# A change to a kernel

A Trainium2 kernel in raw Bass. Each change is traced through the code before it is run; then its result is given, and at the end why.

## The inputs

From the reference program:

~~~python
D_MODEL = 1024
BATCH = 1
SEQ = 256
DEPTH = 2
HEAD_DIM = 64
FOX_HEADS = 6
DIL_KV_HEADS = 4
DIL_PATTERNS = ((128, 1), (512, 4), (2048, 16))
DIL_Q_HEADS = DIL_KV_HEADS * len(DIL_PATTERNS)
MOBA_HEADS = 6
MOBA_BLOCK = 256
MOBA_TOPK = 3
Q_BLOCK = 128
ROPE_THETA = 500000.0
ROPE_DIM = HEAD_DIM // 4
N_BRANCH = 3
D_FF = -(-(8 * D_MODEL) // (3 * 256)) * 256
LN_EPS = 1e-5
DN_ALPHA = (2 * DEPTH) ** 0.25
DN_BETA = (8 * DEPTH) ** -0.25
IN_SIZES = (FOX_HEADS * HEAD_DIM, FOX_HEADS * HEAD_DIM, FOX_HEADS * HEAD_DIM, FOX_HEADS,
            DIL_Q_HEADS * HEAD_DIM, DIL_KV_HEADS * HEAD_DIM, DIL_KV_HEADS * HEAD_DIM,
            MOBA_HEADS * HEAD_DIM, MOBA_HEADS * HEAD_DIM, MOBA_HEADS * HEAD_DIM,
            N_BRANCH * D_MODEL)
D_IN = sum(IN_SIZES)
kernel_name = 'hybrid_fox_dilated_moba_deepnorm'
_drawn_inputs = setup_inputs
def setup_inputs(seed: int = 0) -> dict:
    key = jax.random.key(seed)
    ks = jax.random.split(key, 20)
    f32 = jnp.float32
    in_scales = (1.0, 1.0, DN_BETA, 0.1, 1.0, 1.0, DN_BETA, 1.0, 1.0, DN_BETA, 1.0)
    col_scale = jnp.concatenate([jnp.full((n,), sc, f32) for n, sc in zip(IN_SIZES, in_scales)])
    wa = FOX_HEADS * HEAD_DIM
    wb = DIL_KV_HEADS * HEAD_DIM
    wc = MOBA_HEADS * HEAD_DIM
    nrm = lambda k, shp: jax.random.normal(k, shp, f32)
    return {
        'x': nrm(ks[0], (BATCH, SEQ, D_MODEL)),
        'ln_in_g': 1.0 + 0.02 * nrm(ks[1], (D_MODEL,)),
        'ln_in_b': 0.02 * nrm(ks[2], (D_MODEL,)),
        'w_in': nrm(ks[3], (DEPTH, D_MODEL, D_IN)) * D_MODEL ** -0.5 * col_scale,
        'b_f': jax.random.uniform(ks[4], (DEPTH, FOX_HEADS), f32, 2.0, 6.0),
        'w_pa': nrm(ks[5], (DEPTH, wa, D_MODEL)) * wa ** -0.5,
        'w_pb': nrm(ks[6], (DEPTH, wb, D_MODEL)) * wb ** -0.5,
        'w_pc': nrm(ks[7], (DEPTH, wc, D_MODEL)) * wc ** -0.5,
        'w_o': nrm(ks[8], (DEPTH, D_MODEL, D_MODEL)) * D_MODEL ** -0.5 * DN_BETA,
        'ln1_g': 1.0 + 0.02 * nrm(ks[9], (DEPTH, D_MODEL)),
        'ln1_b': 0.02 * nrm(ks[10], (DEPTH, D_MODEL)),
        'w_gate': nrm(ks[11], (DEPTH, D_MODEL, D_FF)) * D_MODEL ** -0.5,
        'w_up': nrm(ks[12], (DEPTH, D_MODEL, D_FF)) * D_MODEL ** -0.5,
        'w_down': nrm(ks[13], (DEPTH, D_FF, D_MODEL)) * D_FF ** -0.5 * DN_BETA,
        'ln2_g': 1.0 + 0.02 * nrm(ks[14], (DEPTH, D_MODEL)),
        'ln2_b': 0.02 * nrm(ks[15], (DEPTH, D_MODEL)),
    }
def setup_inputs(seed=0):
    import zlib
    import numpy as np
    out = dict(_drawn_inputs(seed))
    spreads = {}
    factors = {'b_f': 32.824}
    for name, (base, spread) in spreads.items():
        noise = np.random.default_rng([zlib.crc32(name.encode()), seed]).standard_normal(out[name].shape)
        drawn = base * np.exp(spread * noise) if base else spread * noise
        out[name] = __import__('jax').numpy.asarray(drawn.astype(out[name].dtype))
    for name, factor in factors.items():
        out[name] = (out[name] * factor).astype(out[name].dtype)
    return out
~~~

## The kernel

This version passes the check below. Parts that the changes do not touch are left out, as marked.

~~~python
import math
from contextlib import ExitStack
import concourse.bass as bass
from concourse import mybir
F32 = mybir.dt.float32
F32R = mybir.dt.float32r
I32 = mybir.dt.int32
ALU = mybir.AluOpType
ACT = mybir.ActivationFunctionType
P = 128
D_MODEL, SEQ, DEPTH = 1024, 256, 2
HEAD_DIM, ROPE_HALF = 64, 8
ROPE_THETA = 500000.0
FOX_HEADS, DIL_KV_HEADS, MOBA_HEADS = 6, 4, 6
DIL_PATTERNS = ((128, 1), (512, 4), (2048, 16))
GROUPS = len(DIL_PATTERNS)
D_FF = 2816
LN_EPS = 1e-5
ALPHA = (2 * DEPTH) ** 0.25
SCALE = HEAD_DIM ** -0.5
TT = SEQ // P
KT = D_MODEL // P
NW = 512
D_IN = 6662
GATE0 = D_IN - 3 * D_MODEL
BIG = 1e30
# ... lines 27 to 38 left out
BRANCH_HEADS = [FOX_HEADS, DIL_KV_HEADS, MOBA_HEADS]
K_PAIR = [3, 6, 3]
HI_SLOTS, RAW_SLOTS = 5, 3
PAIRS = [h // 2 for h in BRANCH_HEADS]
# ... lines 43 to 54 stand in the diff
    out = {}
    order = []
    def piece(name, transfers, nk, cols):
        out[name] = (transfers, nk, cols)
        order.append(name)
    for c, (c0, width, _) in enumerate(QKV):
        if layer == 0 and c == 0:
            continue
        for half in range(2):
            piece(("qkv", c, half), [(rows(w["w_in"], 4 * half, 4, c0, width), 0, width)], 4, width)
    for b, name in enumerate(("w_pa", "w_pb", "w_pc")):
        for n in range(2):
            for half in range(2):
                c0 = GATE0 + b * D_MODEL + n * NW
# ... lines 69 to 71 left out
    for half in range(2):
# ... lines 73 to 75 left out
        for half in range(2):
# ... lines 77 to 90 left out
class Counts:
    def __init__(self):
        self.n = {}
    def next(self, key):
        self.n[key] = self.n.get(key, 0) + 1
        return self.n[key]
def write_plan(orders, base):
    plan = []
    count = Counts()
    gu_use = [0]
    def bank(b):
        return b, count.next(("bank", b))
    spare = [7, 6]
# ... lines 104 to 111 left out
        use = aux_bank()
# ... lines 113 to 166 left out
    def scale(t, *halves):
# ... lines 168 to 170 left out
        for nh in halves:
# ... lines 172 to 194 left out
    def turn_rows(t, *parts):
        for k0, nk, *other in parts:
            use = other[0] if other else aux_bank()
            turned.update({("first", t, k): use for k in range(k0, k0 + nk)})
            plan.append(("turn_rows", t, k0, nk, use))
    def split_rows(t):
        plan.append(("split_rows", t))
# ... lines 202 to 213 stand in the diff
        at = {name: base[layer] + n for n, name in enumerate(order)}
        g0 = 3 * layer
        units = [(b, p, t) for b in range(3) for p in range(PAIRS[b]) for t in range(TT)]
        stage_of = {}
# ... lines 218 to 221 left out
        def tick():
            k = tick_at[0]
            tick_at[0] += 1
            if 0 <= k - 1 < len(units):
                if stage_of[k - 1]["b"] == 1:
                    plan.append(("sum", stage_of[k - 1]))
                else:
                    weigh(stage_of[k - 1])
# ... lines 230 to 239 stand in the diff
                joint = b != 1
                banks = stage_of[k - 1]["s"] if joint and t else [bank(4), bank(5)]
                stage_of[k] = dict(b=b, p=p, t=t, s=banks, u=u, w=(t + 1) * P, off=(t + 1) * P if joint else 0,
# ... lines 243 to 250 left out
        def half_tick():
            k = tick_at[0] - 1
            if 0 <= k - 1 < len(units) and stage_of[k - 1]["b"] == 1:
                weigh(stage_of[k - 1])
                free_hi()
# ... lines 256 to 261 stand in the diff
                d = stage_of[k]
                d["o"] = aux_bank()
                plan.append(("values", d, g0 + d["b"], count.next("values")))
                for t in range(TT):
                    y_turned[d["b"], t] = d["o"]
# ... lines 267 to 329 left out
        if layer == 0:
            def first_mm(t, quarter, use, blocks=(0, 1)):
# ... lines 332 to 373 left out
        for c in range(2, len(QKV)):
            if c == 4:
                spare.append(3)
                dense[0] = 2
# ... lines 378 to 383 stand in the diff
                    qkv(c, t, (half,), use[t], t == TT - 1, c > 2)
            if c == 2:
                plan.append(("forget", layer, use[TT - 1]))
# ... lines 387 to 495 left out
        for t in range(TT):
# ... lines 497 to 502 left out
            if t and layer < DEPTH - 1:
                turn_x(0, 1)
            statistics({t: down_use[t]}, 1)
# ... lines 506 to 512 stand in the diff
    layer, second = (j - 1) // 2, (j - 1) % 2
    name = "ln2" if second else "ln1"
    return d[name + "_g"][layer], d[name + "_b"][layer]
def trunk(nc, d):
    orders, pieces, base = [], [], []
    for layer in range(DEPTH):
        order, table = layer_pieces(layer, d)
# ... lines 520 to 522 left out
    PLAN = write_plan(orders, base)
    with ExitStack() as ctx:
        def sb(name, shape, dtype=F32):
            return ctx.enter_context(nc.sbuf_tensor(name, shape, dtype))
        def sem(name):
            return ctx.enter_context(nc.semaphore(name))
        bank = [ctx.enter_context(nc.psum_tensor(f"bank{b}", [P, 512], F32)) for b in range(8)]
        raw = [sb(f"raw{s}", [P, 2048]) for s in range(RAW_SLOTS)]
        w_hi = [sb(f"w_hi{s}", [P, 2048], F32R) for s in range(HI_SLOTS)]
        w_lo = [sb(f"w_lo{s}", [P, 2048], F32R) for s in range(HI_SLOTS)]
        x = [sb(f"x{t}", [P, D_MODEL]) for t in range(TT)]
        act_parts = sb("act_parts", [P, KT, 2, SEQ], F32R)
        hi = {"act": act_parts[:, :, 0, :], "y": sb("y_hi", [P, 6, SEQ], F32R)}
        lo = {"act": act_parts[:, :, 1, :], "y": sb("y_lo", [P, 6, SEQ], F32R)}
# ... lines 537 to 543 stand in the diff
        prob = [[both_probs[t][:, e, :] for e in range(2)] for t in range(TT)]
        gain_bias = shared[:, 0:2 * D_MODEL].rearrange("p (a n) -> p a n", a=2)
        prob_t_squares = sb("prob_t_squares", [P, D_MODEL])
        prob_t = prob_t_squares[:, 0:6 * P].rearrange("p (a n) -> p a n", a=3)
        squares_out = prob_t_squares[:, :]
        act_fns = sb("act_fns", [P, 2048])
        act_fn = [act_fns[:, s * 512:(s + 1) * 512] for s in range(4)]
# ... lines 551 to 557 stand in the diff
        denom = sb("denom", [P, 8])
        rdenom = sb("rdenom", [P, 8])
# ... lines 560 to 570 left out
        mean_var = sb("mean_var", [P, TT, 2])
# ... lines 572 to 574 left out
        half_var = sb("half_var", [P, TT])
        rstd = sb("rstd", [P, TT])
        newton = sb("newton", [P, TT])
        row_sum = sb("row_sum", [P, TT, 2])
# ... lines 579 to 582 left out
        def table(width):
            nonlocal col
# ... lines 585 to 594 stand in the diff
        sin = table(TT * ROPE_HALF).rearrange("p (t i) -> p t i", t=TT)
        raw_full = [sem(f"raw_full{s}") for s in range(RAW_SLOTS)]
        first_loaded = [sem(f"first_loaded{q}") for q in range(QUARTERS)]
        first_split = sem("first_split")
        first_hi = sem("first_hi")
# ... lines 600 to 607 stand in the diff
        lo_done = sem("lo_done")
        piece_used = sem("piece_used")
# ... lines 610 to 619 left out
        x_ready = sem("x_ready")
# ... lines 621 to 624 left out
        squares_ready = sem("squares_ready")
        root_ready = sem("root_ready")
# ... lines 627 to 633 stand in the diff
        log_ready = sem("log_ready")
        logf_ready = sem("logf_ready")
# ... lines 636 to 641 left out
        dve_own = sem("dve_own")
# ... lines 643 to 647 left out
        for i, (transfers, _, _) in enumerate(pieces):
            so_far[slot_of(i, RAW_SLOTS)] += 16 * len(transfers)
            raw_count.append((raw_full[slot_of(i, RAW_SLOTS)], so_far[slot_of(i, RAW_SLOTS)]))
        def weights(ring, i, n_rows):
            _, nk, cols = pieces[i]
# ... lines 653 to 655 left out
        def source(src, buf, k, t):
            if src == "x":
                return x[t][:, k * P:(k + 1) * P]
            if src == "merged":
                return merged[t][:, k * P:(k + 1) * P]
# ... lines 661 to 679 stand in the diff
                    half = slice(nh * NW, (nh + 1) * NW)
                    sp.dma_start(x[t][:, half], d["x"][t * P:(t + 1) * P, half]).then_inc(x_loaded[t][nh], 16)
# ... lines 682 to 688 stand in the diff
            load_x(1, 0, 1)
            load_first(2)
            load_first(3)
            norms, put_off = TT, None
            for step in PLAN:
                if step[0] == "hi":
# ... lines 695 to 702 stand in the diff
                                     d["b_f"].rearrange("l h -> (l h)").partition_broadcast(P)
                                     ).then_inc(tables_loaded, 16)
                    if i >= RAW_SLOTS:
                        wait_lo(sp, i - RAW_SLOTS)
# ... lines 707 to 712 stand in the diff
                            load_gain_bias(norms // TT)
                            put_off = None
# ... lines 715 to 721 left out
            for t in range(TT):
                for nh in range(2):
                    sp.wait_ge(x_ready, 2 * (TT * 2 * DEPTH + t) + nh + 1)
                    sp.dma_start(d["out"][t * P:(t + 1) * P, nh * NW:(nh + 1) * NW],
                                 x[t][:, nh * NW:(nh + 1) * NW]).then_inc(out_done, 16)
            sp.wait_ge(out_done, 16 * TT * 2)
        @block.gpsimd
        def _(pool):
            own = 0
            def link(ins):
                nonlocal own
                own += 1
                ins.then_inc(pool_own, 1)
                pool.wait_ge(pool_own, own)
# ... lines 736 to 741 left out
            for step in PLAN:
                if step[0] in ("spread", "sum") and not tables_known:
                    pool.wait_ge(tables_loaded, 48)
                    tables_known = True
                if step[0] == "spread" and step[6] is not None and step[6]["rope"]:
# ... lines 747 to 756 left out
                    pool.wait_ge(drained[b], n)
                    link(pool.tensor_tensor(rc, v, c4, ALU.mult))
                    link(pool.tensor_tensor(rs, v, s4, ALU.mult))
# ... lines 760 to 769 stand in the diff
                    pool.tensor_tensor(rstd[:, t:t + 1], var_eps[:, t:t + 1], exponent[:, :],
                                       ALU.pow).then_inc(first_root, 1)
# ... lines 772 to 779 left out
                elif step[0] == "sum":
# ... lines 781 to 784 left out
                    pool.tensor_tensor(pr[:, :, 0:w], pr[:, :, 0:w], pr[:, :, 2 * w:3 * w],
                                       ALU.add).then_inc(summed, 1)
        @block.scalar
        def _(act):
            own = 0
            def link(ins):
                nonlocal own
                own += 1
# ... lines 793 to 799 stand in the diff
                kind = step[0]
                if kind == "hi":
                    i = step[1]
                    act.wait_ge(*raw_count[i])
                    if i >= HI_SLOTS:
                        how, r = step[2]
                        if how == "filled":
                            act.wait_ge(filled[r[0]], r[1])
                        else:
                            act.wait_ge(piece_used, r)
                    act.copy(weights(w_hi, i, HI_SLOTS), weights(raw, i, RAW_SLOTS)).then_inc(hi_done, 1)
                elif kind == "turn":
                    _, src, buf, k0, nk, t, dst, dk, (b, n), _, idx = step
                    act.wait_ge(filled[b], n)
                    act.copy(hi[dst][:, dk:dk + nk, t * P:(t + 1) * P],
                             group_view(bank[b], nk, P)).then_inc(turn_hi, 1)
# ... lines 816 to 843 left out
                elif kind == "forget":
                    _, layer, _ = step
# ... lines 846 to 858 left out
                elif kind == "scores" and not (step[1]["b"] == 1 and step[1]["t"]) or kind == "late_exp":
                    u = step[1]
                    for e, (b, n) in enumerate(u["s2"] or u["s"]):
# ... lines 862 to 865 left out
                        else:
                            act.wait_ge(drained[b], n)
                        act.activation(pr, pr, ACT.Exp, bias=neg_max[:, slot:slot + 1], scale=-1.0,
                                       accum_out=denom[:, slot:slot + 1]).then_inc(exp_done, 1)
                elif kind == "turn_p":
                    u = step[1]
                    b, n = u["pt"]
                    act.wait_ge(filled[b], n)
                    if u["values_of"] is not None:
# ... lines 875 to 881 stand in the diff
                        act.wait_ge(summed, u["sum_n"])
                    act.wait_ge(inverse_done, u["weigh_n"])
# ... lines 884 to 888 left out
                elif kind == "values":
                    _, u, _, _ = step
                    b, n = u["o"]
                    act.wait_ge(filled[b], n)
                    act.copy(hi["y"][:, Y_SLOTS[u["b"]][u["p"]], :], bank[b][:, 0:SEQ]).then_inc(y_hi_done, 1)
                elif kind == "gate":
                    _, nh, t, (b, n), last_merge = step
                    act.wait_ge(filled[b], n)
                    if last_merge is not None:
                        act.wait_ge(merge_done, last_merge)
                    act.activation(act_fn[2 * nh + t][:, :], bank[b][:, :], ACT.Tanh, scale=0.5).then_inc(drained[b], 1)
                elif kind == "first_norm" and step[1] == 0:
# ... lines 901 to 903 left out
                    act.activation(rstd[:, 0:1], mean_var[:, 0, 1:2], ACT.Abs_reciprocal_sqrt,
                                   bias=eps[:, :]).then_inc(first_root, 1)
# ... lines 906 to 912 stand in the diff
                        act.wait_ge(drained[b], n)
                    act.copy(hi["act"][:, :, t * P:(t + 1) * P], group_view(merged[t], KT, P)).then_inc(first_hi, 1)
                elif kind == "statistics":
                    for t, _ in step[1]:
# ... lines 917 to 920 left out
                        if step[3] == 2 * DEPTH:
                            act.wait_ge(squares_ready, means)
                            act.activation(rstd[:, t:t + 1], square_sum[:, t:t + 1], ACT.Abs_reciprocal_sqrt, bias=eps[:, :],
                                           scale=1.0 / D_MODEL).then_inc(root_ready, 1)
                elif kind == "hidden":
                    _, c, t, (b, n), _ = step
                    act.wait_ge(filled[b], n)
# ... lines 928 to 940 left out
        def _(dve):
            own = 0
            def mark(ins):
                nonlocal own
                own += 1
                ins.then_inc(dve_own, 1)
            def settle():
                dve.wait_ge(dve_own, own)
            means = 0
            def link(ins):
                mark(ins)
                settle()
            for step in PLAN:
                kind = step[0]
                if kind == "lo":
                    i, parts = step[1], step[2]
# ... lines 957 to 977 left out
                elif kind == "forget":
# ... lines 979 to 989 left out
                    dve.tensor_scalar(neg_logf[:, :, :], neg_logf[:, :, :], -1.0 / SCALE, None,
                                      ALU.mult).then_inc(logf_ready, 1)
                    dve.wait_ge(logf_hi_done, layer + 1)
                    at_heads = [m[:, :, :].rearrange("p t (q c) -> p t q c", q=4)[:, :, :, 0:FOX_HEADS]
                                for m in (logf_lo, logf_hi)]
                    dve.tensor_tensor(at_heads[0], neg_logf[:, :, :].unsqueeze(2).broadcast_to([P, TT, 4, FOX_HEADS]),
                                      at_heads[1].bitcast(F32), ALU.subtract).then_inc(logf_lo_done, 1)
                elif kind == "forget_sum":
                    _, layer, (b, n) = step
                    dve.wait_ge(cum_hi_done, layer + 1)
                    for r in (32, 96):
                        ins = dve.tensor_tensor(cum_row[r:r + 32, :], bank[b][r:r + 32, 0:P + SEQ],
                                                cum_row[r:r + 32, :].bitcast(F32), ALU.subtract)
# ... lines 1003 to 1008 stand in the diff
                        masks = [prob[t][e][:, 0:w] for e in range(2)]
                        for e, (b, n) in enumerate(u["s"]):
                            dve.wait_ge(filled[b], n)
                            mark(dve.tensor_tensor(masks[e], bank[b][:, 0:P], causal[:, k0:SEQ], ALU.add))
                        settle()
                    for e, (b, n) in enumerate(u["s"]):
# ... lines 1015 to 1017 left out
                        dve.wait_ge(filled[b], n)
                        if u["rows_free"] is not None:
                            dve.wait_ge(filled[u["rows_free"][0]], u["rows_free"][1])
# ... lines 1021 to 1046 left out
                elif kind == "values":
                    _, u, _, y_n = step
# ... lines 1049 to 1066 left out
                elif kind == "hidden_turned":
                    _, c, j, uses, idx, turned_n = step
# ... lines 1069 to 1082 left out
                elif kind == "hidden":
# ... lines 1084 to 1086 left out
                    dve.tensor_tensor(a[:, 256:512], a[:, 0:256], bank[b][:, 256:512],
                                      ALU.mult).then_inc(drained[b], 1)
                elif kind == "statistics":
                    _, uses, times, j = step
                    for t, src in uses:
                        for nh in range(2):
                            xh = x[t][:, nh * NW:(nh + 1) * NW]
                            b, n = src[nh]
                            dve.wait_ge(filled[b], n)
                            dve.scalar_tensor_tensor(out=xh, in0=xh, scalar=times * ALPHA, in1=bank[b][:, :],
                                                     op0=ALU.mult, op1=ALU.add,
                                                     accum_out=row_sum[:, t, nh:nh + 1]).then_inc(drained[b], 1)
                        for b, n in src:
                            dve.wait_ge(drained[b], n)
                        dve.tensor_scalar(neg_mean[:, t:t + 1], row_sum[:, t, 0:1], row_sum[:, t, 1:2], -1.0 / D_MODEL,
# ... lines 1102 to 1108 stand in the diff
                                                          scalar=neg_mean[:, t:t + 1], in1=gain_bias[:, 0, half],
                                                          op0=ALU.add, op1=ALU.mult))
                        dve.wait_ge(squares_ready, means)
# ... lines 1112 to 1114 left out
                        dve.wait_ge(root_ready, means)
                        link(dve.scalar_tensor_tensor(out=newton[:, t:t + 1], in0=rstd[:, t:t + 1],
                                                      scalar=half_var[:, t:t + 1], in1=rstd[:, t:t + 1],
# ... lines 1118 to 1131 stand in the diff
                        mark(dve.bn_stats(stats[:, t, nh, :], x[t][:, nh * NW:(nh + 1) * NW]))
                    settle()
                    if t:
                        link(dve.bn_aggr(mean_var[:, t, :], stats[:, t, :, :]))
                        dve.tensor_scalar(var_eps[:, one], mean_var[:, t, 1:2], LN_EPS, None,
                                          ALU.add).then_inc(first_var, 1)
# ... lines 1138 to 1183 stand in the diff
                    dve.tensor_tensor(lo["act"][:, :, t * P:(t + 1) * P], group_view(merged[t], KT, P),
                                      hi["act"][:, :, t * P:(t + 1) * P].bitcast(F32),
                                      ALU.subtract).then_inc(first_split, 1)
                elif kind == "scale":
                    _, t, idx, nh = step
                    half = slice(nh * NW, (nh + 1) * NW)
                    dve.scalar_tensor_tensor(out=x[t][:, half], in0=merged[t][:, half], scalar=rstd[:, t:t + 1],
                                             in1=gain_bias[:, 1, half], op0=ALU.mult, op1=ALU.add).then_inc(x_ready, 1)
                    if nh:
                        dve.wait_ge(x_ready, 2 * idx)
        @block.tensor
        def _(pe):
            def take(use):
                b, n = use
                if n > 1:
                    pe.wait_ge(drained[b], n - 1)
                return bank[b], filled[b]
            cum_use = {}
            pe.wait_ge(logf_zeroed, 2)
            for step in PLAN:
                kind = step[0]
                if kind == "warm":
# ... lines 1206 to 1227 stand in the diff
                        pe.wait_ge(x_ready, 2 * t + k0 // 4 + 1)
                    out, done = take(use)
                    for k in range(nk):
                        ins = pe.transpose(out[:, k * P:(k + 1) * P], source("x", 0, k0 + k, t), ident)
                    ins.then_inc(done, 1)
                elif kind == "first_mm":
                    _, t, q, use, rows = step
                    pe.wait_ge(first_loaded[q], 16)
                    for k in rows:
                        at_k = 2 * q + k
                        if at_k == 0:
                            take(use)
                        pe.wait_ge(drained[rows[k][0]], rows[k][1])
# ... lines 1241 to 1244 left out
                if kind == "mm":
                    _, i, t, (lhs, slots), outs, frees, (lb, ln), full = step
                    _, nk, cols = pieces[i]
# ... lines 1248 to 1255 left out
                    for o, (use, c0, width, start, stop) in enumerate(outs):
                        for k, at_k in enumerate(slots):
                            xh = hi[lhs][:, at_k, t * P:(t + 1) * P]
# ... lines 1259 to 1267 left out
                elif kind == "mm_turned":
                    _, i, j, half, use, ready = step
# ... lines 1270 to 1280 left out
                    for long in lengths:
                        begins = half == 0 and long
                        ends = half == 1 and long == lengths[1]
                        for part, k, cols in blocks:
                            out, at_k = bank[use[part][0]], ACT_SLOTS[half][k]
# ... lines 1286 to 1356 left out
                elif kind in ("scores", "scores2"):
                    u, g = step[1], step[2]
                    pair, t, w = u["p"], u["t"], u["w"]
# ... lines 1360 to 1376 left out
                elif kind == "turn_p":
                    u = step[1]
                    pe.wait_ge(weighed, u["weigh_n"])
                    out, done = take(u["pt"])
                    for j in range(u["t"] + 1):
                        for e in range(2):
                            c0 = (2 * j + e) * P
                            ins = pe.transpose(out[:, c0:c0 + P], prob[u["t"]][e][:, j * P:(j + 1) * P], ident)
                    ins.then_inc(done, 1)
                elif kind == "values":
                    _, u, g, _ = step
                    pb_, pn = u["pt"]
                    pe.wait_ge(drained[pb_], pn)
                    out, done = take(u["o"])
                    for j in range(TT):
# ... lines 1392 to 1398 stand in the diff
    import numpy as np
# ... lines 1400 to 1406 stand in the diff
    dil = [np.where((back >= 0) & (back % dil == 0) & (back // dil <= window // dil), 0.0, -BIG).astype(f32)
           for window, dil in DIL_PATTERNS]
    freq = np.power(f32(ROPE_THETA), -np.arange(ROPE_HALF, dtype=f32) * f32(2.0) / f32(2 * ROPE_HALF)).astype(f32)
# ... lines 1410 to 1416 stand in the diff
def kernel(**inputs):
    import numpy as np
    import concourse.bacc as bacc
# ... lines 1420 to 1422 left out
    for name in _INS:
        a = np.ascontiguousarray(inputs[name])
        if name == "x":
            a = a.reshape(SEQ, D_MODEL)
# ... lines 1427 to 1434 stand in the diff
    trunk(nc, d)
    r = run_bass_kernel_spmd(nc, [arrays], core_ids=[0])
    return r.results[0]["out"].reshape(1, SEQ, D_MODEL)
~~~

## The check

Each version is built for the chip and then run in the instruction-level simulator with its race detector on. The run must end, and the outputs must be finite and agree with the reference within bounds. A version can fail by a data race, a semaphore race, a deadlock, NaN or inf, wrong values, a read of memory that it has not written, or a refusal by the build. The simulator fills memory that was never written with NaN and refuses most reads of bytes that still belong to an earlier tile.

## Change 1, to the kernel above

~~~diff
--- before.py
+++ after.py
@@ -43,12 +43,13 @@
 ACT_SLOTS = [[0, 1, 2, 3], [4, 5, 6, 7]]
 Y_SLOTS = [[0, 1, 2], [3, 4], [5, 0, 1]]
 HELD = 3
-WARM = 8
-SPREAD_ORDER = [(0, 0, 0), (0, 1, 0), (0, 0, 1), (0, 1, 1), (1, 0, 0), (1, 0, 1), (1, 1, 0), (1, 1, 1)]
+WARM = 20
 QUARTERS = 4
 STAGES = 2
 FFN_CHUNKS = D_FF // 256
 TURNED = 2
+OTHER_PROB_T = [PAIRS[0] - 1, sum(PAIRS) - 1]
+LATE_VALUES = [q * TT - 1 for q in OTHER_PROB_T]
 def layer_pieces(layer, w):
     def rows(m, k0, nk, c0, width):
         return m[layer, k0 * P:(k0 + nk) * P, c0:c0 + width].rearrange("(k p) n -> p k n", p=P)
@@ -202,12 +203,10 @@
         turned[t, 0] = turned[t, 1] = ("rows", t + 1)
     norm[0] = TT
     norm_n.update({t: t + 1 for t in range(TT)})
-    spread_rows = [[bank(2 + 2 * a + j) for j in range(2)] for a in range(2)]
     plan.append(("warm", WARM))
-    plan.append(("spread_rows", spread_rows))
-    plan.append(("first_norm", 0, spread_rows))
+    plan.append(("first_norm", 0))
     turn_rows(0, (0, 1), (1, 1, bank(1)))
-    plan.append(("first_norm", 1, spread_rows))
+    plan.append(("first_norm", 1))
     staged = [0]
     events = []
     for layer, order in enumerate(orders):
@@ -230,10 +229,16 @@
             if 0 <= k - 2 < len(units):
                 d = stage_of[k - 2]
                 d["pt"] = aux_bank()
-                d["values_of"] = stage_of[k - 3] if d["t"] == 0 and k >= 3 else None
+                pair = (k - 2) // TT
+                before = [q for q in range(pair) if q not in OTHER_PROB_T]
+                d["values_of"] = (stage_of[before[-1] * TT + TT - 1]
+                                  if d["t"] == 0 and before and pair not in OTHER_PROB_T else None)
                 d["last"] = k - 2 == len(units) - 1
                 plan.append(("turn_p", d))
-            value_products(k - 3)
+            if k - 3 == len(units) - 1:
+                value_products(k - 3 - TT)
+            if k - 3 not in LATE_VALUES:
+                value_products(k - 3)
             if k < len(units):
                 b, p, t = units[k]
                 u = layer * len(units) + k
@@ -256,6 +261,7 @@
             if 0 <= k < len(units) and stage_of[k]["s2"] is not None:
                 plan.append(("late_exp", stage_of[k]))
             if k - 2 == PAIRS[0] * TT - 1:
+                value_products(k - 2 - TT)
                 value_products(k - 2)
         def value_products(k):
             if 0 <= k < len(units) and stage_of[k]["t"] == TT - 1 and "o" not in stage_of[k]:
@@ -378,6 +384,8 @@
             use = [dense_bank() if c > 3 else bank(2 * (c % 2) + t) for t in range(TT)]
             for half in range(2):
                 for t in range(TT):
+                    if (layer, c, half, t) == (0, 2, 1, 0):
+                        plan.append(("complete_rows",))
                     if (c, half, t) in ((2, 1, TT - 1), (3, 1, 0)):
                         attending[0] = True
                         hi_held[0] = c == 3
@@ -506,7 +514,8 @@
             if t == 0 or layer == DEPTH - 1:
                 scale(t, 0, 1)
     return plan
-TABLE_COLS = P + SEQ + GROUPS * SEQ + 2 * TT * ROPE_HALF
+TABLE_COLS = SEQ + GROUPS * SEQ + 2 * TT * ROPE_HALF
+FIRST_COLS = P + 2 * KT
 def norm_params(d, j):
     if j == 0:
         return d["ln_in_g"], d["ln_in_b"]
@@ -537,7 +546,8 @@
         values = [sb(f"values{s}", [P, TT, 384]) for s in range(2)]
         qk_parts = [sb(f"qk_parts{s}", [P, 8, 2, SEQ], F32R) for s in range(2)]
         qk_lo, qk_hi = [[parts[:, :, j, :] for parts in qk_parts] for j in range(2)]
-        stage = [sb(f"stage{s}", [P, 512]) for s in range(STAGES)]
+        stages = sb("stages", [P, STAGES * 512])
+        stage = [stages[:, s * 512:(s + 1) * 512] for s in range(STAGES)]
         shared = sb("shared", [P, 2 * GROUPS * (P + SEQ)])
         both_probs = [shared[:, 0:2 * GROUPS * P].rearrange("p (e k) -> p e k", e=2),
                       shared[:, 2 * GROUPS * P:].rearrange("p (e k) -> p e k", e=2)]
@@ -551,7 +561,13 @@
         first_raw = [(shared, act_fns)[q // 2][:, (q % 2) * 1024:(q % 2 + 1) * 1024].rearrange("p (k n) -> p k n", k=2)
                      for q in range(QUARTERS)]
         merged = [sb(f"merged{t}", [P, D_MODEL]) for t in range(TT)]
-        tables = sb("tables", [P, TABLE_COLS])
+        tables = sb("tables", [P, FIRST_COLS + TABLE_COLS])
+        def prob_t_of(u):
+            pair = u["u"] // TT % sum(PAIRS)
+            for other, place in zip(OTHER_PROB_T, (merged[0], stages)):
+                if pair == other:
+                    return place[:, 0:6 * P].rearrange("p (a n) -> p a n", a=3)
+            return prob_t
         cum_row = sb("cum_row", [P, P + SEQ], F32R)
         pick = sb("pick", [P, FOX_HEADS], F32R)
         neg_max = sb("neg_max", [P, 8])
@@ -585,10 +601,8 @@
             col += width
             return tables[:, col - width:col]
         ident = table(P)
+        gain_cols, bias_cols = table(KT), table(KT)
         upper, pick_table = squares_out[:, 0:SEQ], squares_out[:, SEQ:SEQ + FOX_HEADS]
-        norm_rows = squares_out[0:4, 288:288 + NW + 4]
-        rows_hi, rows_lo = w_hi[HI_SLOTS - 1][:, 0:NW], w_lo[HI_SLOTS - 1][:, 0:NW]
-        row_pick = w_hi[HI_SLOTS - 1][:, NW:NW + 4]
         causal = table(SEQ)
         dil_mask = table(GROUPS * SEQ).rearrange("p (g k) -> p g k", g=GROUPS)
         cos = table(TT * ROPE_HALF).rearrange("p (t i) -> p t i", t=TT)
@@ -600,8 +614,7 @@
         first_var = sem("first_var")
         first_root = sem("first_root")
         first_quarter = sem("first_quarter")
-        rows_hi_done = sem("rows_hi_done")
-        rows_lo_done = sem("rows_lo_done")
+        rows_complete = sem("rows_complete")
         filled = [sem(f"filled{b}") for b in range(8)]
         drained = [sem(f"drained{b}") for b in range(8)]
         hi_done = sem("hi_done")
@@ -627,7 +640,6 @@
         x_loaded = [[sem(f"x_loaded{t}_{nh}") for nh in range(2)] for t in range(TT)]
         gb_loaded = sem("gb_loaded")
         ident_loaded = sem("ident_loaded")
-        norms_loaded = sem("norms_loaded")
         eps_ready = sem("eps_ready")
         tables_loaded = sem("tables_loaded")
         neg_abs_ready = sem("neg_abs_ready")
@@ -661,19 +673,22 @@
             return act_fn[2 * buf + t][:, 256 + k * P:256 + (k + 1) * P]
         def group_view(ap, groups, width):
             return ap[:, 0:groups * width].rearrange("p (g k) -> p g k", g=groups)
+        first_chunk = next(step[3] for step in PLAN if step[0] == "first_mm" and step[1:3] == (TT - 1, QUARTERS - 1))
         first_turns = [[step[4] for step in PLAN if step[0] == "turn_rows" and step[1] == t] for t in range(TT)]
         block = ctx.enter_context(nc.Block())
         @block.sync
         def _(sp):
+            def broadcast_gain_bias(j):
+                g, b = norm_params(d, j)
+                sp.dma_start(gain_bias[:, 0, :], g.partition_broadcast(P)).then_inc(gb_loaded, 16)
+                sp.dma_start(gain_bias[:, 1, :], b.partition_broadcast(P)).then_inc(gb_loaded, 16)
             def load_gain_bias(j):
-                g, b = norm_params(d, j)
                 if j % 2:
                     b_pt, n_pt = last_probs
                     sp.wait_ge(filled[b_pt], n_pt)
                 else:
                     sp.wait_ge(x_ready, 2 * TT * j)
-                sp.dma_start(gain_bias[:, 0, :], g.partition_broadcast(P)).then_inc(gb_loaded, 16)
-                sp.dma_start(gain_bias[:, 1, :], b.partition_broadcast(P)).then_inc(gb_loaded, 16)
+                broadcast_gain_bias(j)
             last_probs = None
             def load_x(t, *halves):
                 for nh in halves:
@@ -682,7 +697,6 @@
             def load_first(q):
                 src = d["w_in"][0, 2 * q * P:2 * (q + 1) * P, 0:NW].rearrange("(k p) n -> p k n", p=P)
                 sp.dma_start(first_raw[q], src).then_inc(first_loaded[q], 16)
-            sp.dma_start(norm_rows, d["norms"]).then_inc(norms_loaded, 16)
             load_x(0, 1)
             load_first(0)
             load_first(1)
@@ -695,8 +709,7 @@
                     i = step[1]
                     transfers, nk, cols = pieces[i]
                     if i == RAW_SLOTS:
-                        sp.dma_start(tables[:, P:], d["tables"][:, P:TABLE_COLS]).then_inc(tables_loaded, 16)
-                        sp.wait_ge(rows_lo_done, 1)
+                        sp.dma_start(tables[:, FIRST_COLS:], d["tables"][:, 0:TABLE_COLS]).then_inc(tables_loaded, 16)
                         sp.dma_start(squares_out[:, 0:SEQ + FOX_HEADS], d["tables"][:, TABLE_COLS:]
                                      ).then_inc(tables_loaded, 16)
                         sp.dma_start(f_bias[:, :, :].rearrange("p l h -> p (l h)"),
@@ -707,6 +720,9 @@
                     dst = weights(raw, i, RAW_SLOTS).rearrange("p (k n) -> p k n", k=nk)
                     for src, c0, width in transfers:
                         sp.dma_start(dst[:, :, c0:c0 + width], src).then_inc(raw_count[i][0], 16)
+                    if i == 2 * RAW_SLOTS - 1:
+                        sp.wait_ge(filled[first_chunk[0]], first_chunk[1])
+                        broadcast_gain_bias(0)
                     if put_off is not None:
                         put_off -= 1
                         if put_off == 0:
@@ -760,10 +776,13 @@
                     link(pool.tensor_tensor(v[:, :, 0, :], rc[:, :, 0, :], rs[:, :, 1, :], ALU.subtract))
                     pool.tensor_tensor(v[:, :, 1, :], rc[:, :, 1, :], rs[:, :, 0, :], ALU.add).then_inc(roped, 1)
                     pool.wait_ge(roped, ev["rope_n"])
-                elif step[0] == "spread_rows":
-                    pool.wait_ge(rows_hi_done, 1)
-                    pool.tensor_tensor(rows_lo[0:4, :], norm_rows[:, 0:NW], rows_hi[0:4, :].bitcast(F32),
-                                       ALU.subtract).then_inc(rows_lo_done, 1)
+                elif step[0] == "complete_rows":
+                    pool.wait_ge(gb_loaded, 32)
+                    for t in range(TT):
+                        for b, n in first_turns[t]:
+                            pool.wait_ge(drained[b], n)
+                        link(pool.tensor_tensor(x[t][:, :], x[t][:, :], gain_bias[:, 0, :], ALU.mult))
+                        pool.tensor_tensor(x[t][:, :], x[t][:, :], gain_bias[:, 1, :], ALU.add).then_inc(rows_complete, 1)
                 elif step[0] == "first_norm" and step[1]:
                     t = step[1]
                     pool.wait_ge(first_var, t + 1)
@@ -793,7 +812,7 @@
                 ins.then_inc(act_own, 1)
                 act.wait_ge(act_own, own)
             act.dma_start(x[0][:, 0:NW], d["x"][0:P, 0:NW]).then_inc(x_loaded[0][0], 16)
-            act.dma_start(tables[:, 0:P], d["tables"][:, 0:P]).then_inc(ident_loaded, 16)
+            act.dma_start(tables[:, 0:FIRST_COLS], d["norms"]).then_inc(ident_loaded, 16)
             means = 0
             last_turned = max(step[5] for step in PLAN if step[0] == "hidden_turned")
             for step in PLAN:
@@ -875,7 +894,7 @@
                         vb, vn = u["values_of"]["o"]
                         act.wait_ge(filled[vb], vn)
                     t = u["t"]
-                    act.copy(prob_t[:, t:2 * t + 1, :], group_view(bank[b], t + 1, 2 * P)).then_inc(drained[b], 1)
+                    act.copy(prob_t_of(u)[:, t:2 * t + 1, :], group_view(bank[b], t + 1, 2 * P)).then_inc(drained[b], 1)
                 elif kind == "weigh":
                     u = step[1]
                     if u["b"] == 1:
@@ -906,7 +925,13 @@
                 elif kind == "turn_rows":
                     _, t, k0, nk, (b, n) = step
                     act.wait_ge(filled[b], n)
-                    act.copy(merged[t][:, k0 * P:(k0 + nk) * P], bank[b][:, 0:nk * P]).then_inc(drained[b], 1)
+                    act.wait_ge(ident_loaded, 16)
+                    for k in range(nk):
+                        at_k = k0 + k
+                        ins = act.activation(merged[t][:, at_k * P:(at_k + 1) * P], bank[b][:, k * P:(k + 1) * P],
+                                             ACT.Identity, scale=gain_cols[:, at_k:at_k + 1],
+                                             bias=bias_cols[:, at_k:at_k + 1])
+                    ins.then_inc(drained[b], 1)
                 elif kind == "split_rows":
                     t = step[1]
                     for b, n in first_turns[t]:
@@ -1003,6 +1028,8 @@
                     ins.then_inc(drained[b], 1)
                 elif kind == "scores":
                     u = step[1]
+                    if u["u"] == 0:
+                        dve.wait_ge(rows_complete, TT)
                     t, w, k0 = u["t"], u["w"], SEQ - u["w"]
                     masks = [causal[:, k0:SEQ]] * 2
                     if u["first_n"]:
@@ -1102,7 +1129,7 @@
                                           ALU.add, ALU.mult).then_inc(mean_ready, 1)
                         means += 1
                         dve.wait_ge(mean_ready, means)
-                        dve.wait_ge(gb_loaded, 32 * j)
+                        dve.wait_ge(gb_loaded, 32 * (j + 1))
                         for nh in range(2):
                             half = slice(nh * NW, (nh + 1) * NW)
                             mark(dve.scalar_tensor_tensor(out=merged[t][:, half], in0=x[t][:, half],
@@ -1118,14 +1145,8 @@
                                                       op0=ALU.mult, op1=ALU.mult))
                         link(dve.scalar_tensor_tensor(out=rstd[:, t:t + 1], in0=newton[:, t:t + 1], scalar=1.5,
                                                       in1=rstd[:, t:t + 1], op0=ALU.add, op1=ALU.mult))
-                elif kind == "spread_rows":
-                    mark(dve.memset(w_hi[HI_SLOTS - 1][:, 0:NW + 4].bitcast(F32), 0.0))
-                    mark(dve.memset(rows_lo.bitcast(F32), 0.0))
-                    settle()
-                    dve.wait_ge(norms_loaded, 16)
-                    dve.tensor_copy(w_hi[HI_SLOTS - 1][0:4, 0:NW + 4], norm_rows).then_inc(rows_hi_done, 1)
                 elif kind == "first_norm":
-                    _, t, (gain, bias) = step
+                    t = step[1]
                     one = slice(t, t + 1)
                     for nh in range(2):
                         dve.wait_ge(x_loaded[t][nh], 16)
@@ -1138,46 +1159,24 @@
                     else:
                         dve.bn_aggr(mean_var[:, t, :], stats[:, t, :, :]).then_inc(first_var, 1)
                         dve.wait_ge(first_var, 1)
-                    mark(dve.tensor_scalar(half_var[:, one], mean_var[:, t, 1:2], LN_EPS, -0.5, ALU.add, ALU.mult))
-                    def centre(nh, c0, c1):
-                        b, n = gain[nh]
-                        dve.wait_ge(filled[b], n)
-                        xh = x[t][:, nh * NW + c0:nh * NW + c1]
-                        return dve.scalar_tensor_tensor(out=xh, in0=xh, scalar=mean_var[:, t, 0:1], in1=bank[b][:, c0:c1],
-                                                        op0=ALU.subtract, op1=ALU.mult)
-                    def complete(nh, c0, c1):
-                        b, n = bias[nh]
-                        dve.wait_ge(filled[b], n)
-                        xh = x[t][:, nh * NW + c0:nh * NW + c1]
-                        return dve.scalar_tensor_tensor(out=xh, in0=xh, scalar=rstd[:, one], in1=bank[b][:, c0:c1],
-                                                        op0=ALU.mult, op1=ALU.add)
+                    link(dve.tensor_scalar(half_var[:, one], mean_var[:, t, 1:2], LN_EPS, -0.5, ALU.add, ALU.mult))
+                    def normalise(c0, c1):
+                        return dve.tensor_scalar(x[t][:, c0:c1], x[t][:, c0:c1], mean_var[:, t, 0:1], rstd[:, one],
+                                                 ALU.subtract, ALU.mult)
                     def correct_root():
                         dve.wait_ge(first_root, t + 1)
                         link(dve.scalar_tensor_tensor(out=newton[:, one], in0=rstd[:, one], scalar=half_var[:, one],
                                                       in1=rstd[:, one], op0=ALU.mult, op1=ALU.mult))
                         link(dve.scalar_tensor_tensor(out=rstd[:, one], in0=newton[:, one], scalar=1.5,
                                                       in1=rstd[:, one], op0=ALU.add, op1=ALU.mult))
-                    if t:
-                        for nh in range(2):
-                            b, n = gain[nh]
-                            centre(nh, 0, NW).then_inc(drained[b], 1)
-                            dve.wait_ge(drained[b], n)
-                            if nh == 0:
-                                settle()
-                                correct_root()
-                            complete(nh, 0, NW).then_inc(x_ready, 1)
-                    else:
-                        link(centre(0, 0, 2 * P))
-                        correct_root()
-                        complete(0, 0, 2 * P).then_inc(first_quarter, 1)
-                        link(centre(0, 2 * P, NW))
-                        complete(0, 2 * P, NW).then_inc(x_ready, 1)
-                        link(centre(1, 0, NW))
-                        complete(1, 0, NW).then_inc(x_ready, 1)
+                    correct_root()
+                    done = 0
+                    if t == 0:
+                        done = 2 * P
+                        normalise(0, done).then_inc(first_quarter, 1)
+                    normalise(done, NW).then_inc(x_ready, 1)
+                    normalise(NW, D_MODEL).then_inc(x_ready, 1)
                     dve.wait_ge(x_ready, 2 * (t + 1))
-                    if t:
-                        for spare, (b, n) in zip((row_sum[:, 0, 0:1], row_sum[:, 0, 1:2]), bias):
-                            dve.memset(spare, 0.0).then_inc(drained[b], 1)
                 elif kind == "split_rows":
                     t = step[1]
                     dve.wait_ge(first_hi, t + 1)
@@ -1206,22 +1205,9 @@
                     for _ in range(step[1]):
                         pe.matmul(bank[1][:, 0:SEQ], logf_hi[:, 0, :], logf_lo[:, :, :].rearrange("p t n -> p (t n)"),
                                   start=True, stop=True)
-                elif kind == "spread_rows":
-                    pe.wait_ge(rows_hi_done, 1)
-                    for j, a, p in SPREAD_ORDER:
-                        use = step[1][a][j]
-                        if p == 0:
-                            take(use)
-                        else:
-                            pe.wait_ge(rows_lo_done, 1)
-                        r = 2 * a + j
-                        ins = pe.matmul(bank[use[0]][:, :], row_pick[:, r:r + 1].broadcast_to([P, P]),
-                                        (rows_hi, rows_lo)[p], start=p == 0, stop=p == 1)
-                        if p:
-                            ins.then_inc(filled[use[0]], 1)
-                    pe.wait_ge(ident_loaded, 16)
                 elif kind == "turn_rows":
                     _, t, k0, nk, use = step
+                    pe.wait_ge(ident_loaded, 16)
                     if t == 0 and k0 < 2:
                         pe.wait_ge(first_quarter, 1)
                     else:
@@ -1392,7 +1378,7 @@
                         for e in range(2):
                             rows, h = slice(e * HEAD_DIM, (e + 1) * HEAD_DIM), 2 * u["p"] + e
                             ins = pe.matmul(out[rows, j * P:SEQ], values[g % 2][:, j, h * HEAD_DIM:(h + 1) * HEAD_DIM],
-                                            prob_t[:, 2 * j:2 + j, e * P:(e + 1) * P],
+                                            prob_t_of(u)[:, 2 * j:2 + j, e * P:(e + 1) * P],
                                             start=j == 0, stop=j == TT - 1)
                     ins.then_inc(done, 1)
 def constant_tables():
@@ -1400,7 +1386,6 @@
     row = np.arange(P)[:, None]
     col = np.arange(SEQ)[None, :]
     f32 = np.float32
-    ident = np.eye(P, dtype=f32)
     upper = np.where(row <= col, 1.0, 0.0).astype(f32)
     back = row + P - col
     causal = np.where(back >= 0, 0.0, -BIG).astype(f32)
@@ -1410,7 +1395,7 @@
     angle = [(np.arange(t * P, (t + 1) * P, dtype=f32)[:, None] * freq[None, :]).astype(f32) for t in range(TT)]
     head = np.arange(FOX_HEADS)[None, :]
     pick = ((row % 32 == head) & (row // 64 == head % 2)).astype(f32)
-    parts = [ident, causal, *dil, *[np.cos(a) for a in angle], *[np.sin(a) for a in angle], upper, pick]
+    parts = [causal, *dil, *[np.cos(a) for a in angle], *[np.sin(a) for a in angle], upper, pick]
     return np.ascontiguousarray(np.concatenate(parts, axis=1).astype(f32))
 _INS = ["x", "ln_in_g", "ln_in_b", "w_in", "b_f", "w_pa", "w_pb", "w_pc", "w_o", "ln1_g", "ln1_b",
         "w_gate", "w_up", "w_down", "ln2_g", "ln2_b"]
@@ -1427,8 +1412,8 @@
         arrays[f"in_{name}"] = a
     arrays["in_tables"] = constant_tables()
     arrays["in_norms"] = np.ascontiguousarray(np.concatenate(
-        [np.concatenate([np.asarray(inputs[name]).reshape(2, NW) for name in ("ln_in_g", "ln_in_b")], axis=0),
-         np.eye(4, dtype=np.float32)], axis=1))
+        [np.eye(P, dtype=np.float32)] + [np.asarray(inputs[name]).reshape(KT, P).T for name in ("ln_in_g", "ln_in_b")],
+        axis=1))
     for name, a in arrays.items():
         d[name[3:]] = nc.dram_tensor(name, a.shape, mybir.dt.from_np(a.dtype), kind="ExternalInput").ap()
     d["out"] = nc.dram_tensor("out", [SEQ, D_MODEL], F32, kind="ExternalOutput").ap()
~~~

### Trace

1. Hunks in order.
- Constants: `WARM` 8 to 20, `SPREAD_ORDER` gone, `OTHER_PROB_T` and `LATE_VALUES` new.
- Plan head: `spread_rows` and its uses of banks 2 to 5 go; `first_norm` steps become two-tuples.
- `tick`: `values_of` chosen by list, two value products delayed. `half_tick`: one extra product. New plan step `complete_rows`.
- Tables: `FIRST_COLS` = 144. `stages` is one buffer. `prob_t_of` picks `prob_t`, `merged[0]` or `stages`.
- Semaphores: `rows_complete` in; `rows_hi_done`, `rows_lo_done`, `norms_loaded` out.
- Sync: `broadcast_gain_bias(0)` after piece 5; the `rows_lo_done` wait goes.
- Pool: `complete_rows` rewrites `x[t]`. ACT: `turn_rows` applies gain and bias per partition.
- DVE: wait on `rows_complete`, `gb_loaded` at `32 * (j + 1)`, shorter first norm. PE: `spread_rows` gone, `ident_loaded` wait moved.
- Host: new `in_norms`, identity leaves `in_tables`.

2. Constants. `PAIRS` = [3, 2, 3], 16 units, 8 pairs. `OTHER_PROB_T` = [2, 7] and `LATE_VALUES` = [3, 13]. These are the odd units of pairs 1 and 6, each just before a redirected pair.

3. Are all value products emitted exactly once? Unit 1 goes at k=4. At k=6 unit 3 is skipped. At k=7 `half_tick` has k-2 = 5 and emits `value_products(3)`, then 5. At k=8 unit 5 already has `"o"`. Units 7, 9 and 11 go at k=10, 12, 14. Unit 13 is skipped at k=16. At k=18, k-3 = 15 emits 13, then 15. All eight appear, given that `half_tick` runs at k=7, whose caller is left out.

4. Does `prob_t` get overwritten before it is read? Pair 1, t=0 (k=4): before = [0], waits for unit 1's product, planned in the same tick. Pair 2: None, written to `merged[0]`, so pair 1's data in `prob_t` survives until k=7. Pair 3 (k=8): before = [0, 1], `stage_of[3]`, whose product is planned at k=7. Pair 4 uses unit 7, pair 5 unit 9, pair 6 unit 11. Pair 7 writes `stages`; pair 6 stays in `prob_t` until k=18. The next write there, squares or layer 1's pair 0, comes after later PE work. On PE each `turn_p` precedes the product that ACT waits for, except pair 3's, whose product is planned earlier, at k=7; it needs only `weighed` and its bank, so no new cycle appears. `u["u"] // TT % sum(PAIRS)` gives the local pair in layer 1 too, since u = 16 + k.

5. Is `merged[0]` free for pair 2? In layer 0 it held the turned rows, read by the ACT and DVE splits and the first products; Q and K of this layer derive from those. In layer 1 `scale` reads it before `x_ready`, which precedes turning x. Afterwards the branch-0 merge writes it, but the projection that feeds the merge has `K_PAIR[0]` = 3 pairs, pair 2 included. PE runs matmuls in program order, so `values` of unit 5 has finished reading by the projection's `filled`. The merge lines are left out; this dependence follows from the data.

6. Is `stages` free for pair 7? It takes 768 of 1024 columns and crosses from stage 0 into stage 1. The old content is roped q and k, transposed by PE before branch 2's scores. ACT waits `filled` of the later `turn_p`, which orders those reads. Layer 1's staging follows PE products issued after unit 15's `values`. Left-out spread lines are not guessed at; the dependence holds for q and k.

7. View shapes: the 768 columns become [P, 3, 256]. t=0 writes group 0, t=1 writes groups 1 and 2. `2 * j:2 + j` reads 0:2 for j=0 and 2:3 for j=1, with 256 and 128 output columns. `place` is fp32 like `prob_t`.

8. Tables. `ident` takes 0:128, `gain_cols` 128:136, `bias_cols` 136:144, and `causal` begins at 144, where the sync DMA writes `tables[:, FIRST_COLS:]`. `TABLE_COLS` = 256 + 768 + 32 = 1056; the host concatenates the same, then 256 + 6 for `squares_out[:, 0:262]`. Host columns `reshape(KT, P).T` give element [p, k] = g[k*128 + p], the feature that row p of transposed block k holds. The count of 48 for `tables_loaded` still has its three DMAs.

9. SBUF growth is 16 columns, 64 bytes. The visible large buffers (raw 24, w_hi 40, w_lo 40, x 8, act 16, y 12, values 6, qk 32, stages 4, shared 9, squares 4, act_fns 8, merged 8 KiB) make 211, tables 4.7, `cum_row` 1.5. The small ones are partly left out, so the total cannot be formed. It exceeds 208 KiB already in the passing code, so the limit applied must be nearer 224, and 64 bytes is slight.

10. First norm arithmetic. bn_aggr for t=0 is awaited by `first_var`; `half_var` is now `link`ed; `correct_root` waits `first_root` and links both steps, so both [P,1] scalars are settled before `normalise`. The same-engine stale-scalar hazard of the Trainium skill's VectorE page is closed by `link`. Increments: t=0 gives `first_quarter` 1 and `x_ready` 2; t=1 brings 4. The wait is `2 * (t + 1)`. The row_sum memsets only drained bias banks, whose uses are gone.

11. Counts after removal: banks 2 to 5 start at n=1 from the same `count`, so `take` skips its wait. Warm matmuls write bank 1, then `turn_rows` takes it; PE order covers this and nobody reads in between.

12. ACT `turn_rows`: up to four Identity activations from PSUM to SBUF with [P,1] fp32 scale and bias, legal. It waits `filled` and `ident_loaded`; only the last increments `drained`. ACT's queue is strict FIFO, so the last completion covers the earlier ones. PE now waits `ident_loaded` before its first transpose.

13. `complete_rows`: are x's earlier accesses done? Pool waits all `drained` of `first_turns[t]`, which follow PE's transposes and thus `x_ready`. The multiply is linked before the add, so a Pool core cannot meet unfinished data; the x rows of the two t differ. Later readers are DVE statistics, after `dve.wait_ge(rows_complete, TT)` at unit 0. The residual equals the old complete row.

14. `shared` is both `first_raw[0]`, `first_raw[1]` and `gain_bias`. Sync waits `filled` of the (1, 3) `first_mm` use before broadcasting, after all PE reads of quarters 0 and 1 in plan order. DVE's first probability write waits `rows_complete`, so Pool has finished reading gain and bias. That closes both ends.

15. `gb_loaded`: could 32 be met by a mix? The next pair of transfers waits on late probabilities, which follow `rows_complete`, itself after 32. Statistics j waits 32*(j+1), and j=1 gives 64 for two loads. The count agrees.

16. Deadlock? Sync issues pieces 3 to 5 after `wait_lo` of 0 to 2. Layer 0's pieces start at c=1, so piece 2 is c=2 half 0, split before `complete_rows` at half 1. `first_mm` needs nothing from that Pool step. DVE blocks for `rows_complete` only at scores, planned after it, as `qkv` ticks only for `c > 2`. No cycle is visible.

17. The removed `rows_lo_done` wait stood before the DMA into `squares_out`; both the use of `norm_rows` there and the use of `w_hi[4]` vanished. No printed wait on a removed semaphore remains.

18. Weighing: no fault was found. The riskiest access is the broadcast into `shared`, closed by `sp.wait_ge(filled[first_chunk[0]], first_chunk[1])` and the DVE wait on `rows_complete`; next is `merged[0]` as probability storage, closed by PE order through the projection. Remaining doubt lies in left-out merge and staging lines. The forecast is a pass.

Verdict before the run: it passes the check (chance of passing: 88 in 100).

### Result

The version passed the check. It also gave the right result on a Trainium2 chip.

## Why change 1 passed

A near version failed with a data race:

~~~text
RaceCondition: Single-core race (core 0)
READ(half_var) without proper synchronization with prior op WRITE(half_var) which is DVE instruction #4, but this READ is only synchronized with DVE instructions through #3.
Prior Instruction I-1903 : DVE TensorScalarPtr wait:S[first_var]>=1 out=[dt.float32@half_var_set:[[2, 128], [1, 1]]] in=[dt.float32@mean_var_set+1:[[4, 128], [1, 1]], 0.00001, -0.5] op0=AluOpType.add reverse0=False op1=AluOpType.mult reverse1=False apply_transpose=False is_tensor_scalar_addr=False is_scalar_tensor_tensor=False is_tensor_tensor_scan=False negate_second_output=False  update:S[dve_own]++1
[cut]
~~~

From that version to this one:

~~~diff
--- before.py
+++ after.py
@@ -1160,5 +1160,5 @@
                         dve.bn_aggr(mean_var[:, t, :], stats[:, t, :, :]).then_inc(first_var, 1)
                         dve.wait_ge(first_var, 1)
-                    mark(dve.tensor_scalar(half_var[:, one], mean_var[:, t, 1:2], LN_EPS, -0.5, ALU.add, ALU.mult))
+                    link(dve.tensor_scalar(half_var[:, one], mean_var[:, t, 1:2], LN_EPS, -0.5, ALU.add, ALU.mult))
                     def normalise(c0, c1):
                         return dve.tensor_scalar(x[t][:, c0:c1], x[t][:, c0:c1], mean_var[:, t, 0:1], rstd[:, one],
~~~

The version holds because every value that `correct_root` uses is settled first. The place where it could most easily have broken is the line that writes `half_var`:

`link(dve.tensor_scalar(half_var[:, one], mean_var[:, t, 1:2], LN_EPS, -0.5, ALU.add, ALU.mult))`

`link` is `mark` plus `settle`, so VectorE waits for `dve_own` before `correct_root` reads `half_var[:, one]` as a [P,1] scalar.

The near version had `mark` there. Its message says the READ of `half_var` is synchronized only through DVE instruction #3, while the WRITE is #4 and updates `dve_own`. The wait on `first_root` does not cover that write: ACT computes `rstd` from `mean_var`, Pool from `var_eps`, and of VectorE both have waited only for `first_var`, which is raised by an instruction before the write of `half_var`. The reader is not named; the first `scalar_tensor_tensor` in `correct_root` is the likely one.

Before the change, `mark` was enough, because `link(centre(0, 0, 2 * P))` or, for t=1, an explicit `settle()` stood between write and read. The change removed both.

The rule comes from the message and from the VectorE page: program order on VectorE does not make a read after write safe, least of all for a per-partition scalar. Of the other new accesses, the riskiest close by `rows_complete`, by `filled` of `first_chunk`, and by PE order.

The trace in hindsight. The forecast was right. Step 10 decided it: it names `half_var` as `link`ed and cites the stale-scalar hazard, which is the near version's fault.

Step 9 stands: recounted, the large buffers are 24+40+40+8+16+12+6+32+4+9+4+8+8 = 211 KiB, which is above 208 KiB before this change too.

Step 5 misreads `K_PAIR[0]` as a count of pairs. `K_PAIR` is [3, 6, 3] while `PAIRS` is [3, 2, 3], so the count is `PAIRS[0]`; both are 3, and the step's conclusion stands.

Steps 3, 5, 6 and 16 rested partly on left-out lines; the pass settles their doubts for the simulator.

To carry over. When a change removes VectorE instructions between a marked write and its reader, check whether a removed `link` or `settle()` was the only wait covering that write, especially where the value is read as a [P,1] scalar.
